# A change to a kernel

A Trainium2 kernel in Tile. Each change is traced through the code before it is run; then its result is given, and at the end why.

## The inputs

From the reference program:

~~~python
D_MODEL = 1024
BATCH = 1
SEQ = 1024
DEPTH = 1
GRID_W = 64
CTX_LEN = 256
D_MIX = D_MODEL
SSD_WIDTH = D_MIX // 2
SSD_HEADDIM = 64
SSD_HEADS = SSD_WIDTH // SSD_HEADDIM
SSD_GROUPS = 2
HEADS_PER_GROUP = SSD_HEADS // SSD_GROUPS
SSD_STATE = 128
SSD_CONV = 3
SSD_CHUNK = 128
XBC_WIDTH = SSD_WIDTH + 2 * SSD_GROUPS * SSD_STATE
FNET_WIDTH = D_MIX // 4
FNET_GROUPS = 4
FNET_GDIM = FNET_WIDTH // FNET_GROUPS
POOL_WINDOWS = (2, 4, 8, 16)
POOL_WIDTH = D_MIX // 4
POOL_GDIM = POOL_WIDTH // len(POOL_WINDOWS)
D_FF = 256 * ((8 * D_MODEL // 3 + 255) // 256)
FFN_CONV = 3
OFF_Z = 0
OFF_XBC = OFF_Z + SSD_WIDTH
OFF_DT = OFF_XBC + XBC_WIDTH
OFF_FNET = OFF_DT + 2 * SSD_HEADS
OFF_POOL = OFF_FNET + FNET_WIDTH
N_IN = OFF_POOL + POOL_WIDTH
ALPHA = (2.0 * DEPTH) ** 0.25
BETA = (8.0 * DEPTH) ** -0.25
EPS = 1e-6
kernel_name = "hybrid_ssd_fourier_pool_convffn_prefix"
~~~

## The kernel

This version passes the check below. Parts that the changes do not touch are left out, as marked.

~~~python
import math
from contextlib import ExitStack
import concourse.bass as bass
import concourse.tile as tile
from concourse import mybir
from concourse._compat import with_exitstack
F32 = mybir.dt.float32
F32R = mybir.dt.float32r
AF = mybir.ActivationFunctionType
ALU = mybir.AluOpType
PSUM = bass.MemoryType.PSUM
P = 128
D = 1024
T = 1024
NT = T // P
KD = D // P
NCTX = 256
DFF = 2816
NPAIR = DFF // P
ALPHA = 2.0 ** 0.25
EPS = 1e-6
def rev_ap(t, hi, n):
    a = t[:, hi : hi + 1]
    return bass.AP(a.tensor, a.offset, [list(a.ap[0]), [-1, n]])
# ... lines 25 to 30 left out
):
    nc = tc.nc
    V, S, G, TE = nc.vector, nc.scalar, nc.gpsimd, nc.tensor
# ... lines 34 to 36 left out
    cp = ctx.enter_context(tc.tile_pool(name="cp", bufs=1))
    hp = ctx.enter_context(tc.tile_pool(name="hp", bufs=1))
    psx = [None, None, None]
    def open_psum(na, nb):
        if psx[0] is not None:
            psx[0].close()
        psx[:] = ExitStack(), na, nb
        psx.append(psx[0].enter_context(tc.tile_pool(name=f"ps{na}", bufs=1, space=PSUM, reuse_waits="tile")))
    open_psum(3, 2)
    sm = ctx.enter_context(tc.tile_pool(name="sm", bufs=2))
    qp = ctx.enter_context(tc.tile_pool(name="qp", bufs=1))
    slx = ExitStack()
    sl = slx.enter_context(tc.tile_pool(name="sl", bufs=1))
    def psa(name):
        return psx[-1].tile([P, 1024], F32, tag="A", name=name, bufs=psx[1])
    def psb(name):
        return psx[-1].tile([P, 512], F32, tag="B", name=name, bufs=psx[2])
    def qt(tag, name, shape=(P, 1024), dt=F32):
        return qp.tile(list(shape), dt, tag=tag, name=name)
    rings = {"raw": ("wr0", "wr1"), "W": ("W0", "W1"), "EM": ("EM0", "EM1"), "wp": ("w0", "w1")}
    rings["EU"] = ("EM0", "q12", "EM1", "q13")
    turn = {}
    def ring(key, name, shape=(P, 1024), dt=F32):
        i = turn[key] = turn.get(key, -1) + 1
        return qt(rings[key][i % len(rings[key])], name, shape, dt)
    def half(tag, name, shape=(P, 512), dt=F32):
        return sl.tile(list(shape), dt, tag=tag, name=name, bufs=2)
    xr = {}
    def load_x(t):
        xr[t] = qt(f"q{t}", f"xr{t}")
        nc.sync.dma_start(xr[t], x[t * P : (t + 1) * P, :])
    load_x(0)
    ident = cp.tile([P, P], F32, name="ident")
    nc.sync.dma_start(ident, k_mat[:, 0, :])
    mat = sl.tile([P, 3, P], F32, name="mat")
# ... lines 72 to 76 left out
    for i, src in enumerate((c, c_ctx, ssd_conv_w, ssd_conv_b, ssd_norm_w, pool_scale, b_ada[:, 0:2048])):
# ... lines 78 to 88 left out
    col = cp.tile([P, 70], F32, name="col")
    V.tensor_copy(col, tp[:, :70])
    V.tensor_scalar(col[:, 62:70], col[:, 62:70], 1.0, None, op0=ALU.add)
    epsc = cp.tile([P, 1], F32, name="epsc")
    V.memset(epsc, EPS)
    sil = cp.tile([P, KD, 32], F32, tag="sil", name="sil")
# ... lines 95 to 97 left out
    def cw(tap, tl):
        return col[:, 16 + tap * 8 + tl : 17 + tap * 8 + tl]
    def cb(tl):
        return col[:, 40 + tl : 41 + tl]
    def htile(tag, name):
        return hp.tile([P, KD, 512], F32R, tag=tag, name=name)
    def newton(r, v, n, name):
        t = sm.tile([P, n], F32, tag=f"rt{n}", name=f"{name}_t")
        if n == 1:
            V.tensor_scalar(t, r, r, v, op0=ALU.mult, op1=ALU.mult)
            V.tensor_scalar(t, t, -0.5, 1.5, op0=ALU.mult, op1=ALU.add)
            q = sm.tile([P, n], F32, tag=f"rq{n}", name=f"{name}_q")
# ... lines 110 to 114 left out
        q = sm.tile([P, n], F32, tag=f"rq{n}", name=f"{name}_q")
        V.tensor_tensor(q, r, t, op=ALU.mult)
        return q
    def rstd(var, n, name, scale=1.0):
        v = sm.tile([P, n], F32, tag=f"rv{n}", name=f"{name}_v")
        V.tensor_scalar(v, var, scale, EPS, op0=ALU.mult, op1=ALU.add)
        s = sm.tile([P, n], F32, tag=f"rs{n}", name=f"{name}_s")
        S.activation(s, v, AF.Sqrt)
        r = sm.tile([P, n], F32, tag=f"rr{n}", name=f"{name}_r")
        V.reciprocal(r, s)
        return newton(r, v, n, name)
    def ln_stats(srcs, name):
        n = len(srcs)
        mv = sm.tile([P, n, 2], F32, tag=f"bmv{n}", name=f"{name}_mv")
        for i, src in enumerate(srcs):
            st = sm.tile([P, 2, 6], F32, tag="bst", name=f"{name}_st{i}")
# ... lines 131 to 134 left out
        nmr = sm.tile([P, n], F32, tag=f"nmr{n}", name=f"{name}_nmr")
# ... lines 136 to 139 left out
        return mv[:, :, 0], r, nmr
    def modulate(xns, c0, c1, sc, sh, hi, lo, tmps, lo_eng, name, via_act=False):
        n = len(xns)
        w, kk = n * P, 4 // n
# ... lines 144 to 165 left out
    def cycle(*items):
        st = [-1]
        def nxt():
            st[0] += 1
            return items[st[0] % len(items)]
        return nxt
    def split(raw, hi, lo, eng=None):
        S.activation(hi, raw, AF.Identity)
        return (eng or G).tensor_tensor(lo, raw, hi.bitcast(F32), op=ALU.subtract)
    ZW = 264
    def wraw(name):
        return ring("raw", name, [P, 4, ZW])
    wtags = cycle(("wh0", "wl0"), ("wh1", "wl1"))
    def wblock(c0, name, tags=None):
        raw = wraw(f"{name}_r")
        rv = raw[:].rearrange("p a b -> p (a b)")[:, 0:1024].rearrange("p (k n) -> p k n", n=P)
        nc.sync.dma_start(rv, w_in[:, c0 : c0 + P].rearrange("(k p) n -> p k n", p=P))
        th, tl = tags or wtags()
        wh, wl = qt(th, f"{name}_h", [P, KD, P], F32R), qt(tl, f"{name}_l", [P, KD, P], F32R)
        split(rv, wh[:], wl[:], V)
        return wh, wl
    def zload(j, q):
        raw = wraw(f"zb{j}{q}_r")
        rows = w_in[q * 512 : (q + 1) * 512, :].rearrange("(k p) n -> p k n", p=P)
        if j == 0:
            nc.sync.dma_start(raw[:, :, 0:16], rows[:, :, 1536:1552])
            nc.sync.dma_start(raw[:, :, 16:ZW], rows[:, :, 0:248])
        else:
            nc.sync.dma_start(raw, rows[:, :, 248:512])
        return raw
    def zsplit(j, q, raw, tags):
        wh, wl = qt(tags[0], f"zb{j}{q}_h", [P, 4, ZW], F32R), qt(tags[1], f"zb{j}{q}_l", [P, 4, ZW], F32R)
        split(raw[:], wh[:], wl[:], G if (j, q) == (1, 1) else V)
        return wh, wl
    wa = {}
    watag = cycle(*(f"q{i}" for i in range(8, 14)))
    def load_wa(qd):
        for kk in range(KD):
            if kk % 2 == 0:
                t = qt(watag(), f"wa{qd}{kk}", [P, 2, 2, 256])
            wa[qd, kk] = t[:, kk % 2]
            src = w_ada[kk * P : (kk + 1) * P, 0:2048].rearrange("p (s n) -> p s n", s=2)
            nc.sync.dma_start(wa[qd, kk], src[:, :, qd * 256 : qd * 256 + 256])
    zb = {}
    ztags = {(0, 0): ("wh0", "wl0"), (0, 1): ("wh1", "wl1"), (1, 0): ("X0", "X1"), (1, 1): ("X2", "X3")}
    def load_z(q):
        zr = [zload(j, q) for j in range(2)]
        for j in range(2):
            zb[j, q] = zsplit(j, q, zr[j], ztags[j, q])
# ... lines 215 to 227 left out
    ada1 = sl.tile([P, 2, 8, 2], F32, name="ada1")
# ... lines 229 to 244 left out
    def latents(gi, c0, c1):
        modulate([xr[4 * gi + i] for i in range(4)], c0, c1, lambda k: ada1[:, 1, k, 0:1], lambda k: ada1[:, 0, k, 0:1],
                 lambda a, b: hh[gi][:, a:b, :], lambda a, b: hl[gi][:, a:b, :], lambda: tmps()(), cycle(V), f"h{gi}")
    def norm(dst, src, mu, r, nmr, i, eng):
        if eng is S:
            S.activation(dst, src, AF.Identity, bias=nmr[:, i : i + 1], scale=r[:, i : i + 1])
        else:
            eng.tensor_scalar(dst, src, mu[:, i : i + 1], r[:, i : i + 1], op0=ALU.subtract, op1=ALU.mult)
# ... lines 253 to 255 left out
    def d3(name):
        return sl.tile([P, 10, 16], F32, name=name)
    dtr = sl.tile([P, 10, 16], F32, tag="dtr", name="dtr")
    zs = nc.dram_tensor("z_scratch", [T, 512], F32, kind="Internal").ap()
    def dt_perm(ap):
        return ap.rearrange("p (d g h) -> p d g h", d=2, g=2)
    def dt_out(tl):
        return dtr[:, tl, :].rearrange("p (g d h) -> p d g h", d=2, g=2)
    def zmm(pt, j, t, k, first, last):
        wh, wl = zb[j, k // 4]
        ah = hh[t // 4][:, k, (t % 4) * P : (t % 4 + 1) * P]
        al = hl[t // 4][:, k, (t % 4) * P : (t % 4 + 1) * P]
        for i, (a, b) in enumerate(((ah, wh), (ah, wl), (al, wh))):
            TE.matmul(pt[:, j * 512 : j * 512 + ZW], a, b[:, k % 4, :], start=first and i == 0, stop=last and i == 2)
    def z_out(t, pt):
        V.tensor_copy(dt_out(t), dt_perm(pt[:, 0:16]))
        zst = ring("EM", f"zst{t}", [P, 512])
        S.activation(zst[:, 0:248], pt[:, 16:ZW], AF.Silu)
        S.activation(zst[:, 248:512], pt[:, 512 : 512 + ZW], AF.Silu)
        nc.sync.dma_start(zs[t * P : (t + 1) * P, :], zst)
    ahead = [psa(f"pz{t}") for t in range(3)]
    def z_part(qd, ts):
        for t in ts:
            for j in range(2):
                for k in range(2 * qd, 2 * qd + 2):
                    zmm(ahead[t], j, t, k, k == 0, k == KD - 1)
# ... lines 282 to 295 left out
    def z_tile(t):
        pt = psa(f"pz{t}")
        for j in range(2):
            for k in range(KD):
                zmm(pt, j, t, k, k == 0, k == KD - 1)
        z_out(t, pt)
    z_tile(3)
    latents(1, 0, 8)
    adar = nc.dram_tensor("ada_scratch", [32, P], F32, kind="Internal").ap()
# ... lines 305 to 307 left out
    def ada_piece(i):
        j, kk, q = i // 16, (i % 16) // 2, i % 2
        o = 2048 + j * 2048 + q * 1024
        if i % 16 < 2:
            aacc[j, q] = qt(f"q{6 + q}", f"aacc{j}{q}")
            G.memset(aacc[j, q], 0.0)
            nc.sync.dma_start(aacc[j, q][0:1, :], b_ada[0:1, o : o + 1024])
        t = qt(ptags[i], f"wad{i}")
        nc.sync.dma_start(t, w_ada[kk * P : (kk + 1) * P, o : o + 1024])
        av = aacc[j, q][:]
        V.scalar_tensor_tensor(av, t, sil[:, kk, 0:1], av, op0=ALU.mult, op1=ALU.add)
    def ada_rows(j):
        assert npiece[0] >= 16 * (j + 1)
        pt = psb(f"pada{j}")
        arw = half("xw", f"arw{j}")
        for b in range(4):
            TE.matmul(pt[32 * b : 32 * b + 32, :], ones[:, 0:32], aacc[j, b // 2][:, (b % 2) * 512 : (b % 2) * 512 + 512],
                      start=True, stop=True)
        S.copy(arw, pt)
        for b in range(4):
            nc.sync.dma_start(adar[j * 16 + b * 4 : j * 16 + b * 4 + 4, :].rearrange("(o a) b -> o (a b)", o=1),
                              arw[32 * b : 32 * b + 1, :])
    npiece = [0]
    def pieces(n):
        for _ in range(n):
            if npiece[0] < 32:
                ada_piece(npiece[0])
                npiece[0] += 1
# ... lines 336 to 348 left out
    def proj_feat(w, pt, mids=()):
        mids = list(mids)
        wh, wl = w
        for k in range(KD):
            for i, (a, b) in enumerate(((wh, hh), (wh, hl), (wl, hh))):
                for q in range(2):
                    TE.matmul(pt[:, q * 512 : q * 512 + 512], a[:, k, :], b[q][:, k, :],
                              start=k == 0 and i == 0, stop=k == KD - 1 and i == 2)
            if k % 2 == 1 and mids:
                for f in mids.pop(0):
                    f()
    def proj_ctx(whk, wlk, pt):
        i = 0
        for k in range(KD):
            ch_, cl_ = hch[k // 4][:, k % 4, :], hcl[k // 4][:, k % 4, :]
            for a, b in ((whk(k), ch_), (whk(k), cl_), (wlk(k), ch_)):
                TE.matmul(pt[:, 0:NCTX], a, b, start=i == 0, stop=i == 23)
                i += 1
    def dt_ctx():
        pt = psb("pdtc")
        proj_ctx(lambda k: zb[0, k // 4][0][:, k % 4, 0:P], lambda k: zb[0, k // 4][1][:, k % 4, 0:P], pt)
        dct = half("xw", "dct", [P, NCTX])
        V.tensor_copy(dct[0:16, :], pt[0:16, 0:NCTX])
        return dct
    par = sl.tile([P, 40], F32, name="par")
# ... lines 374 to 377 left out
    pe = sl.tile([P, 2, 17], F32, name="pe")
    nc.sync.dma_start(pe, k_pool)
    parp = sl.tile([P, 32], F32, name="parp")
# ... lines 381 to 383 left out
    def b10(ap):
        return ap.unsqueeze(1).broadcast_to([P, 10, 16])
    dtv, etot, ecs, ncs, ldt = (d3(n) for n in ("dtv", "etot", "ecs", "ncs", "ldt"))
    nea = sl.tile([P, 16], F32, name="nea")
    wdec = sl.tile([P, 10, 16], F32, name="wdec")
    scr = nc.dram_tensor("cs_scratch", [P, P], F32, kind="Internal").ap()
    dts = {}
    def dsel(ap, d):
        return ap.rearrange("p (t d h) -> p t d h", d=2, h=4)[:, :, d, :]
    def dv(t, tl, d):
        return t[:, tl, :].rearrange("p (g d h) -> p g d h", g=2, d=2)[:, :, d, :]
# ... lines 395 to 420 left out
        S.activation(dt3, dt1, AF.Exp, scale=-1.0)
# ... lines 422 to 443 left out
    def decay_c():
        csf = dts["cs"].rearrange("p t n -> p (t n)")
        pt = psb("pcsT")
        TE.transpose(pt[:, 0:P], csf[:, 0:128], ident)
        csT = half("xw", "csT", [P, P])
        V.tensor_copy(csT, pt[:, 0:P])
        nc.sync.dma_start(scr, csT)
    blocks = [("B", 4), ("C", 6), ("B", 5), ("C", 7), ("x", 0), ("x", 1), ("x", 2), ("x", 3)]
    bT, cT, btok, xtok = [None] * 2, [None] * 2, [None] * 2, [None] * 4
    btc = sl.tile([P, 2, 256], F32, name="btc")
    xtc = [None]
    def xch(ch):
        return xtok[ch // 2][:, ch % 2, :]
    def conv1d(pt, n, tl, acc):
        S.activation(acc[:, 0:n], pt[:, 0:n], AF.Identity, bias=cb(tl), scale=cw(1, tl))
        V.scalar_tensor_tensor(acc[:, 1:n], pt[:, 0 : n - 1], cw(0, tl), acc[:, 1:n], op0=ALU.mult, op1=ALU.add)
        V.scalar_tensor_tensor(acc[:, 0 : n - 1], pt[:, 1:n], cw(2, tl), acc[:, 0 : n - 1], op0=ALU.mult, op1=ALU.add)
        S.activation(acc[:, 0:n], acc[:, 0:n], AF.Silu)
# ... lines 462 to 502 left out
    ms = nc.dram_tensor("m_scratch", [NT, P, 1024], F32, kind="Internal").ap()
    later = mybir.dt.uint32
    skip = sl.tile([P, NT, 8], F32, name="skip")
    below = sl.tile([P, P], F32, name="below")
    V.tensor_tensor(below, ones, tri_f, op=ALU.subtract)
    junk = sl.tile([P, P], F32, name="junk")
    def chunk_pre(ch, g):
# ... lines 510 to 512 left out
        gt = sl.tile([P, P], F32, tag="gt", name=f"gt{ch}{g}", bufs=2)
        V.tensor_copy(gt, pg[:, 0:P])
        gd = sm.tile([P, 1], F32, tag="gd", name=f"gd{ch}{g}")
# ... lines 516 to 520 left out
        E, U = eu[:, 0], eu[:, 1]
# ... lines 522 to 536 left out
    def pre(n):
        return [lambda a=pres.pop(0): chunk_pre(*a) for _ in range(min(n, len(pres)))]
    dct = [None]
    def dtc():
        dct[0] = dt_ctx()
# ... lines 542 to 557 left out
    ss = nc.dram_tensor("s_scratch", [NT, P, 2, 512], F32, kind="Internal").ap()
    def xweight(eng, src, tl, d, name):
        xw = half("xw", name, [P, 2, 256])
        eng.tensor_tensor(xw[:].rearrange("p g (h q) -> p g h q", q=64),
                          src.rearrange("p (g h q) -> p g h q", g=2, q=64),
                          dv(wdec, tl, d).unsqueeze(3).broadcast_to([P, 2, 4, 64]), op=ALU.mult)
        return xw
    stag = [cycle("q6", "q7"), cycle("q12", "q13")]
    state = [None, None]
    def init_state(d):
        pt = psb(f"pinit{d}")
        xw = [xweight(V if j else G, xtc[0][:, j, :], 8 + j, d, f"xwc{d}{j}") for j in range(2)]
        for g in range(2):
            for j in range(2):
                TE.matmul(pt[:, g * 256 : g * 256 + 256], btc[:, j, g * P : g * P + P], xw[j][:, g, :],
                          start=j == 0, stop=j == 1)
        state[d] = qt(stag[d](), f"st{d}_0", [P, 2, 256])
        S.copy(state[d], pt[:].rearrange("p (g n) -> p g n", g=2))
        nc.sync.dma_start(ss[7 * d][:, d, :], state[d][:].rearrange("p g n -> p (g n)"))
# ... lines 577 to 582 left out
        dst, src = qt(stag[d](), f"st{d}_{n + 1}", [P, 2, 256]), state[d]
# ... lines 584 to 589 left out
    def steps(n):
        return [lambda: state_step(n, 0), lambda: state_step(n, 1)]
    PQW = [None]
    def four_weights():
        pq = qt("q15", "PQW", [P, 768])
        G.memset(pq, 0.0)
        PQ = pq[:, 0:512].rearrange("p (j q n) -> p j q n", j=2, q=2)
# ... lines 597 to 614 left out
    def four_fold(j, f, tag):
# ... lines 616 to 625 left out
        for a, src, op in ((0, fe, ALU.add), (1, fe, ALU.subtract), (2, fo, ALU.subtract), (3, fo, ALU.add)):
# ... lines 627 to 631 left out
        ex = sm.tile([P, 4], F32, tag="fex", name=f"fex{j}")
# ... lines 633 to 638 left out
    def four_chan(j, f4t, ex):
        PQ = PQW[0][0]
# ... lines 641 to 649 left out
        yx = sm.tile([P, 3], F32, tag="fyx", name=f"fyx{j}")
# ... lines 651 to 655 left out
        py = psa(f"py{j}")
# ... lines 657 to 665 left out
        def strided(ap, first, step, n):
            a = ap[:, first : first + 1]
            return bass.AP(a.tensor, a.offset, [list(a.ap[0]), [step, n]])
# ... lines 669 to 679 left out
    W = T + 32
    def proj_p(j, w, mids):
        pt = psa(f"pp{j}")
        proj_feat(w, pt, mids)
        t = qt(f"q{8 + j}", f"pT{j}", [P, W])
        G.memset(t[:, 0:16], 0.0)
        G.memset(t[:, T + 16 : W], 0.0)
        S.copy(t[:, 16 : T + 16], pt)
        return t
    def pool_sums(j, p):
        def wt(name):
            return ring("W", f"{name}_{j}", [P, W])
        s2, s4 = wt("s2"), wt("s4")
# ... lines 693 to 706 left out
    def pool_res(j, p):
        for hf in range(2):
            r = slice(hf * 64, hf * 64 + 64)
            s = psums[j][hf]
            V.scalar_tensor_tensor(p[r, 24 : T + 8], s[r, 24 : T + 8], pe[r, j, 16:17], p[r, 24 : T + 8],
                                   op0=ALU.mult, op1=ALU.subtract)
            for a, b in ((16, 0), (T + 8, 8)):
                V.tensor_tensor(s[r, a : a + 8], s[r, a : a + 8], pe[r, j, b : b + 8], op=ALU.mult)
                V.tensor_tensor(p[r, a : a + 8], s[r, a : a + 8], p[r, a : a + 8], op=ALU.subtract)
    def pool_mix(j, p):
        pool_res(j, p)
        pw = PQW[0][1]
        pts = [psb(f"ppool{j}{q}") for q in range(2)]
        for q in range(2):
            TE.matmul(pts[q], pw[:, j, :], p[:, 16 + q * 512 : 528 + q * 512], start=True, stop=True)
        for q in range(2):
            S.activation(p[:, q * 512 : q * 512 + 512], pts[q], AF.Identity, scale=col[:, 52 + j : 53 + j])
# ... lines 724 to 728 left out
    def chunk_load(ch):
        M = ring("EM", f"M{ch}", [P, 8, P])
        nc.sync.dma_start(M[:].rearrange("p a b -> p (a b)"), ms[ch])
        st = ring("S", f"S{ch}", [P, 2, 512])
        nc.sync.dma_start(st, ss[ch])
        zz = half("bc", f"z{ch}")
        nc.sync.dma_start(zz, zs[ch * P : (ch + 1) * P, :])
        loads[ch] = M, st, zz
    rings["S"] = ("q10", "q11")
    rings["t1"] = ("q4",)
    def chunk_y(ch):
        l = slice(ch * P, ch * P + P)
        xt = xch(ch)
        M, st, zz = loads[ch]
        y = half("xw", f"y{ch}")
        G.tensor_tensor(y[:].rearrange("p (h q) -> p h q", q=64), xt.rearrange("p (h q) -> p h q", q=64),
                        skip[:, ch, :].unsqueeze(2).broadcast_to([P, 8, 64]), op=ALU.mult)
        t1 = ring("t1", f"t1_{ch}", [P, 2, 2, 256])
# ... lines 747 to 754 left out
        for i in range(8):
            TE.matmul(pd[:, i * 64 : i * 64 + 64], M[:, i, :], xt[:, i * 64 : i * 64 + 64], start=True, stop=True)
        for g in range(2):
            V.tensor_tensor(t1[:, g].rearrange("p d (h q) -> p (d h) q", q=64),
# ... lines 759 to 765 left out
        ssq = sm.tile([P, 2], F32, tag="ss", name=f"ss{ch}")
# ... lines 767 to 769 left out
        r = sm.tile([P, 2], F32, tag="sr", name=f"sr{ch}")
        S.activation(r, ssq, AF.Ln, bias=epsc, scale=1.0 / 256.0)
        S.activation(r, r, AF.Exp, scale=-0.5)
        return ch, y, yv, ssq, r
    def chunk_norm(ch, y, yv, ssq, r):
        v = sm.tile([P, 2], F32, tag="sv", name=f"sv{ch}")
        V.tensor_scalar(v, ssq, 1.0 / 256.0, EPS, op0=ALU.mult, op1=ALU.add)
        r = newton(r, v, 2, f"ssn{ch}")
        V.tensor_tensor(yv, yv, r.unsqueeze(2).broadcast_to([P, 2, 256]), op=ALU.mult)
    def chunk_out(ch, y, *_):
        py = psb(f"pyt{ch}")
        for k in range(4):
            TE.transpose(py[:, k * P : k * P + P], y[:, k * P : k * P + P], ident)
        if yT[ch // 2] is None:
            yT[ch // 2] = qt(ytag[ch // 2], f"yT{ch // 2}", [P, 4, 256])
        for k in range(4):
            S.activation(yT[ch // 2][:, k, (ch % 2) * P : (ch % 2) * P + P], py[:, k * P : k * P + P], AF.Identity,
                         scale=col[:, 48 + k : 49 + k])
    def Y(i):
        def f():
            if i > 0:
                chunk_norm(*lastc[0])
            if i < NT:
                cur = chunk_y(order[i])
            if i > 0:
                chunk_out(*lastc[0])
            if i < NT:
                lastc[0] = cur
            if i + 2 < NT:
                chunk_load(order[i + 2])
        return f
    KO = (0, 1, 2, 3, 4, 6, 5, 7)
    wotag = [("wh0", "wl0"), ("wh1", "wl1"), ("X2", "X3"), ("q6", "q15"), ("q14", "q1"), ("q0", "q12"), ("q8", "q9"),
             ("W0", "W1")]
    wo, g1b = {}, [None]
    def wo_prep(i):
        if i == 0:
            g1b[0] = qt("q5", "g1b")
            nc.sync.dma_start(g1b[0], adar[0:8, :].rearrange("a b -> (a b)").partition_broadcast(P))
        k = KO[i]
        raw = ring("raw", f"wor{k}")
        nc.sync.dma_start(raw, w_out[k * P : (k + 1) * P, :])
        (G if i % 2 else V).tensor_tensor(raw, raw, g1b[0], op=ALU.mult)
        wo[k] = qt(wotag[i][0], f"woh{k}", dt=F32R), qt(wotag[i][1], f"wol{k}", dt=F32R)
        split(raw[:], wo[k][0][:], wo[k][1][:], V if i % 2 else G)
    yh, yl = [None, None], [None, None]
    leng = cycle(G, V)
    def yhl():
        if yh[0] is None:
            for q in range(2):
                yh[q], yl[q] = htile(f"H{q}", f"yh{q}"), htile(f"H{2 + q}", f"yl{q}")
    def y_split(*prs):
        yhl()
        for pr in prs:
            q, s = pr // 2, slice((pr % 2) * 256, (pr % 2) * 256 + 256)
            split(yT[pr][:], yh[q][:, 0:4, s], yl[q][:, 0:4, s], leng())
    def fp_split(*js):
        yhl()
        for j in js:
            yy = (f0[0], f1[0], p0, p1)[j]
            for q in (1, 0):
                split(yy[:, q * 512 : q * 512 + 512], yh[q][:, 4 + j, :], yl[q][:, 4 + j, :], leng())
    xatag = ("X0", "EM0", "q7", "q13", "q3", "q2", "q4", "q5")
    xa = [None] * NT
    def out_mm(pt, t, k, first, last):
        q = t // 4
        a = yh[q][:, k, (t % 4) * P : (t % 4 + 1) * P]
        b = yl[q][:, k, (t % 4) * P : (t % 4 + 1) * P]
        for i, (u, v) in enumerate(((a, wo[k][0]), (a, wo[k][1]), (b, wo[k][0]))):
            for nb in range(2):
                TE.matmul(pt[:, nb * 512 : nb * 512 + 512], u, v[:, nb * 512 : nb * 512 + 512],
                          start=first and i == 0, stop=last and i == 2)
    def out_tiles(ts, mids={}):
        pts = [psa(f"pout{t}") for t in ts]
        for i, k in enumerate(KO):
            for f in mids.get(i, ()):
                f()
            for t, pt in zip(ts, pts):
                out_mm(pt, t, k, i == 0, i == KD - 1)
        for t, pt in zip(ts, pts):
            xa[t] = qt(xatag[t], f"xa{t}")
            nc.sync.dma_start(xa[t], x[t * P : (t + 1) * P, :])
            V.scalar_tensor_tensor(xa[t], xa[t], ALPHA, pt, op0=ALU.mult, op1=ALU.add)
# ... lines 853 to 892 left out
    post = ctx.enter_context(tc.tile_pool(name="post", bufs=1, reuse_waits="tile"))
    lng = qt("EM1", "ln1g")
    nc.sync.dma_start(lng, ln1_g[0].partition_broadcast(P))
    lnb = post.tile([P, D], F32, tag="p1", name="ln1b")
    nc.sync.dma_start(lnb, ln1_b[0].partition_broadcast(P))
    a2r = post.tile([16, P], F32, tag="p2", name="a2r")
    nc.sync.dma_start(a2r, adar[8:24, :])
    xd = nc.dram_tensor("x_scratch", [T, D], F32, kind="Internal").ap()
    xnc = cycle(lambda n: qt("q10", n), lambda n: qt("q11", n), lambda n: post.tile([P, D], F32, tag="p0", name=n))
    def post1(t):
        st = ln_stats([xa[t]], f"pn1_{t}")
        V.scalar_tensor_tensor(xa[t], xa[t], st[0], lng, op0=ALU.subtract, op1=ALU.mult)
        V.scalar_tensor_tensor(xa[t], xa[t], st[1], lnb, op0=ALU.mult, op1=ALU.add)
        nc.sync.dma_start(xd[t * P : (t + 1) * P, :], xa[t])
        st = ln_stats([xa[t]], f"ln2_{t}")
        xn = xnc()(f"xn{t}")
        norm(xn, xa[t], *st, 0, V if t < 2 else S)
        return xn
    h2h, h2l = [None, None], [None, None]
    rings["ht2"] = ("wr0", "wr1")
    httmp = cycle(lambda: qt("X1", "h2t", [P, 512]), lambda: post.tile([P, 512], F32, tag="p3", name="h2t"))
    ht4 = cycle(*[lambda g=g: qt(g, "h2t", [P, 512]) for g in ("wr0", "wr1", "X1")], lambda: post.tile([P, 512], F32, tag="p3", name="h2t"))
    def post2(ts, xns):
        q = ts[0] // 4
        if h2h[q] is None:
            h2h[q], h2l[q] = htile(f"H{q}", f"h2h{q}"), htile(f"H{2 + q}", f"h2l{q}")
        o = (min(ts) % 4) * P
        xs = [xn for _, xn in sorted(zip(ts, xns), key=lambda a: a[0])]
        modulate(xs, 0, 8, lambda k: ada2[:, 8 + k : 9 + k], lambda k: ada2[:, k : k + 1],
                 lambda a, b: h2h[q][:, a:b, o : o + 2 * P], lambda a, b: h2l[q][:, a:b, o : o + 2 * P],
                 lambda: (ht4 if ts[0] > 4 else httmp)()(),
                 cycle(G) if ts[0] > 1 else cycle(G, V), f"h2_{ts[0]}", 2 if ts[0] == 1 else 1)
# ... lines 925 to 927 left out
    ada2 = cp.tile([P, 16], F32, name="ada2")
# ... lines 929 to 934 left out
    post2((7, 6), n76)
    n32 = post1(3), post1(2)
    post2((5, 4), n54)
    out_tiles((1,))
    n1 = post1(1)
    out_tiles((0,))
    KS, PS = 3, 5
    KD0 = KD - 2 * KS
    K2, K1 = KD0, KD - KS
    chan = [(n // 2) + (n % 2) * NPAIR for n in range(2 * NPAIR)]
    utags = cycle(("wh0", "wl0"), ("wh1", "wl1"))
    anchor = [None]
    def up_raw(ct):
        raw = ring("ht2", f"wur{ct}", [P, KD, P])
        nc.sync.dma_start(raw, w_up[:, ct * P : (ct + 1) * P].rearrange("(k p) n -> p k n", p=P))
        return raw
    def up_split(ct, raw):
        th, tl = utags()
        wh, wl = qt(th, f"wuh{ct}", [P, KD, P], F32R), qt(tl, f"wul{ct}", [P, KD, P], F32R)
        anchor[0] = split(raw[:], wh[:], wl[:])
        return wh, wl
    def up_weights(n):
        return up_split(chan[n], up_raw(chan[n]))
    cvtag = cycle("p0", "p1", "p2")
    def cvt(name, shape=(P, T)):
        return post.tile(list(shape), F32, tag=cvtag(), name=name)
    ffc = cp.tile([P, 440], F32, tag="sil", name="ffc")
    ffr = post.tile([110, 4, P], F32, tag="p2", name="ffr")
    cwv = ffn_conv_w[0].rearrange("a b (i n) -> (a b i) n", n=P)
    for j in range(3):
        nc.sync.dma_start(ffr[:, j, :], cwv[j * 110 : j * 110 + 110, :])
    nc.sync.dma_start(ffr[0:66, 3, :], cwv[330:396, :])
    nc.sync.dma_start(ffr[66:110, 3, :], ffn_conv_b[0].rearrange("(i n) -> i n", n=P))
    taps = [(dy, dx) for dy in (-1, 0, 1) for dx in (-1, 0, 1) if (dy, dx) != (0, 0)]
    units = []
    seen = set()
    def down_unit(u):
        group, t, nb = u
        xt = post.tile([P, 512], F32, tag="xt", name=f"xt{group[0][0]}_{t}_{nb}", bufs=3)
        xs = xd[t * P : (t + 1) * P, nb * 512 : nb * 512 + 512]
        nc.sync.dma_start(xt, xs)
        pt = psb(f"pdn{group[0][0]}_{t}_{nb}")
        n = 3 * len(group)
        i = 0
        for _, gh, gl, wd in group:
            a, b = gh[:, t * P : (t + 1) * P], gl[:, t * P : (t + 1) * P]
            for u_, v_ in ((a, 0), (a, 1), (b, 0)):
                TE.matmul(pt, u_, wd[nb][:, v_, :], start=i == 0, stop=i == n - 1)
                i += 1
        if (t, nb) in seen:
            V.tensor_tensor(xt, xt, pt, op=ALU.add)
        else:
            V.scalar_tensor_tensor(xt, xt, ALPHA, pt, op0=ALU.mult, op1=ALU.add)
            seen.add((t, nb))
        nc.sync.dma_start(xs, xt)
    lastv = [None]
    def conv2d(pt, ct, rows, acc=None):
        before = lastv[0] if acc is None else None
        if acc is None:
            acc = cvt(f"cv2_{ct}")
        pv = pt[:].rearrange("p (r w) -> p r w", w=64)
        av = acc[:].rearrange("p (r w) -> p r w", w=64)
        for a, b in rows:
            S.activation(acc[:, a * 64 : b * 64], pt[:, a * 64 : b * 64], AF.Identity, bias=ffc[:, 396 + ct : 397 + ct],
                         scale=ffc[:, 176 + ct : 177 + ct])
            for i, (dy, dx) in enumerate(taps):
                w = (dy + 1) * 3 + dx + 1
                r0, r1 = max(a, -dy), min(b, 16 - max(0, dy))
                c0, c1 = max(0, -dx), 64 - max(0, dx)
                dst = av[:, r0:r1, c0:c1]
                with tc.issue_after(before.ins) if before and i == 0 else ExitStack():
                    last = V.scalar_tensor_tensor(dst, pv[:, r0 + dy : r1 + dy, c0 + dx : c1 + dx],
                                                  ffc[:, w * 44 + ct : w * 44 + ct + 1], dst, op0=ALU.mult, op1=ALU.add)
        lastv[0] = last
        return acc
    def up_half(pt, w, q):
        for k in range(KD):
            for j, (a, b) in enumerate(((w[0], h2h), (w[0], h2l), (w[1], h2h))):
                TE.matmul(pt[:, q * 512 : q * 512 + 512], a[:, k, :], b[q][:, k, :],
                          start=k == 0 and j == 0, stop=k == KD - 1 and j == 2)
    def slot():
        if units:
            down_unit(units.pop(0))
    wu = {0: up_weights(0), 1: up_weights(1)}
    n0 = post1(0)
# ... lines 1020 to 1022 left out
    ctx.enter_context(psx[0])
    utags = cycle(("q6", "q15"), ("wh0", "wl0"), ("wh1", "wl1"))
    wu[2] = up_weights(2)
    first = [psa(f"pu_{n}") for n in range(3)]
# ... lines 1027 to 1034 left out
    post2((1, 0), (n1, n0))
    begun = conv2d(first[0], chan[0], [(9, 16)])
    g2b = post.tile([P, D], F32, tag="p3", name="g2b")
    nc.sync.dma_start(g2b, adar[24:32, :].rearrange("a b -> (a b)").partition_broadcast(P))
    utags = cycle(("wh0", "wl0"), ("wh1", "wl1"))
    TTAG = iter(("q0", "q1", "q8", "q9", "q12", "q14", "q2", "q3", "q4"))
    Tt = [[qt(next(TTAG), f"T{j}_{k}", [P, 2, 512], F32R) for k in range(KS)] for j in (1, 2, 3)]
    t4r = [qt("q13", "t4r0", [P, 2, 512]), qt("EM0", "t4r1", [P, 512])]
    eng = cycle(V)
    def t4raw(k):
        return t4r[0][:, k, :] if k < 2 else t4r[1][:]
    def combine(k):
        ta, b22 = qt("q5", f"ta{k}", [P, 2, 512]), qt("q7", f"tb{k}", [P, 512])
        def whole(dst, q, kt):
            eng().tensor_tensor(dst, h2h[q][:, kt, :].bitcast(F32), h2l[q][:, kt, :].bitcast(F32), op=ALU.add)
        b11, b12, b21 = ta[:, 0, :], ta[:, 1, :], t4raw(k)
        whole(b11, 0, K1 + k)
        whole(b12, 1, K1 + k)
        whole(b22, 1, K2 + k)
        whole(b21, 0, K2 + k)
        eng().tensor_tensor(b11, b12, b11, op=ALU.subtract)
        eng().tensor_tensor(b12, b22, b12, op=ALU.subtract)
        eng().tensor_tensor(b22, b22, b11, op=ALU.subtract)
        eng().tensor_tensor(b21, b21, b22, op=ALU.subtract)
        for j, src in ((0, b11), (1, b22), (2, b12)):
            split(src, Tt[j][k][:, 0, :], Tt[j][k][:, 1, :], eng())
    def last_t4():
        for k in range(KS):
            split(t4raw(k), h2h[1][:, K1 + k, :], h2l[1][:, K1 + k, :], eng())
    STAG = ("q5", "q7", "q13", "EM0")
    vw, gw, sw, raws = {}, {}, {}, {}
    def pair_raw(i):
        raws[i] = up_raw(chan[2 * i]), up_raw(chan[2 * i + 1])
    def pair_value(i):
        vw[i] = up_split(chan[2 * i], raws[i][0])
    def split_s(i, j, src):
        split(src, sw[i][j][:, 0], sw[i][j][:, 1])
    def pair_sums(i):
        v, g = raws[i]
        sw[i] = {j: qt(STAG[j - 1], f"S{j}_{i}", [P, 2, KS, P], F32R) for j in range(1, 5)}
        a11, a12, a21, a22 = v[:, K1 : K1 + KS, :], v[:, K2 : K2 + KS, :], g[:, K1 : K1 + KS, :], g[:, K2 : K2 + KS, :]
        G.tensor_tensor(a21, a21, a22, op=ALU.add)
        G.tensor_tensor(a11, a21, a11, op=ALU.subtract)
        split_s(i, 2, a11)
        split_s(i, 1, a21)
        G.tensor_tensor(a12, a12, a11, op=ALU.subtract)
        split_s(i, 4, a12)
        G.tensor_tensor(a11, a22, a11, op=ALU.subtract)
        split_s(i, 3, a11)
    def pair_gate(i):
        n = KD - KS
        wh, wl = qt("X0", f"gwh{i}", [P, n, P], F32R), qt("EM1", f"gwl{i}", [P, n, P], F32R)
        g = raws.pop(i)[1]
        split(g[:, 0:n, :], wh[:], wl[:])
        gw[i] = wh, wl
    def mm(dst, a, b, start=False):
        n = len(a)
        for k in range(n):
            for j, (u, w) in enumerate(((0, 0), (0, 1), (1, 0))):
                TE.matmul(dst, a[k][u], b[k][w], start=start and k == 0 and j == 0, stop=k == n - 1 and j == 2,
                          skip_group_check=True)
    def wk(w, k0, n=KS):
        return [(w[0][:, k, :], w[1][:, k, :]) for k in range(k0, k0 + n)]
    def sk(i, j):
        return [(sw[i][j][:, 0, k, :], sw[i][j][:, 1, k, :]) for k in range(KS)]
    def hk(q, k0, n=KS):
        return [(h2h[q][:, k, :], h2l[q][:, k, :]) for k in range(k0, k0 + n)]
    def tk(j):
        return [(t[:, 0, :], t[:, 1, :]) for t in Tt[j - 1]]
    pv, pq = {}, {}
    def first_product(i):
        pv[i] = psa(f"pu{chan[2 * i]}")
        X, Z = pv[i][:, 0:512], pv[i][:, 512:1024]
        mm(X, wk(vw[i], K1), hk(0, K1), True)
        S.copy(Z, X)
    def pair(i, mid):
        if i not in pv:
            first_product(i)
        X, Z = pv[i][:, 0:512], pv[i][:, 512:1024]
        mm(X, wk(vw[i], K2), hk(0, K2))
        slot()
        mm(Z, sk(i, 2), tk(2))
        pq[i] = psa(f"pu{chan[2 * i + 1]}")
        Y, W_ = pq[i][:, 0:512], pq[i][:, 512:1024]
        S.copy(Y, Z)
        mm(X, wk(vw[i], 0, KD0), hk(0, 0, KD0))
        slot()
        p7 = psb(f"p7_{i}")
        mm(p7, sk(i, 3), tk(3), True)
        s7 = post.tile([P, 512], F32, tag="s7", name=f"s7_{i}")
        S.copy(s7, p7)
        slot()
        mm(Z, sk(i, 1), tk(1))
        seed = S.copy(W_, Z)
        with tc.issue_after(seed.ins):
            down_split()
        slot()
        if i + 1 < NPAIR:
            pair_value(i + 1)
        mm(Y, wk(gw[i], K2), hk(1, K1))
        mm(Z, sk(i, 4), hk(1, K2))
        if i + 1 < NPAIR:
            pair_sums(i + 1)
        mm(Z, wk(vw[i], 0, KD0), hk(1, 0, KD0))
        slot()
        acc_v = conv2d(pv[i], chan[2 * i], [(0, 16)])
        mid()
        if i + 1 < NPAIR:
            first_product(i + 1)
        slot()
        mm(Y, wk(gw[i], 0, KD0), hk(0, 0, KD0))
        slot()
        mm(W_, wk(gw[i], 0, KD0), hk(1, 0, KD0))
        if i + 1 < NPAIR:
            pair_gate(i + 1)
        slot()
        pqv = pq[i][:].rearrange("p (a n) -> p a n", a=2)
        V.tensor_tensor(pqv, pqv, s7.unsqueeze(1).broadcast_to([P, 2, 512]), op=ALU.add)
        return acc_v
    gtags = [("X1", "X2"), ("X3", "q6"), ("q10", "q11")]
    WDT = ("q15", "W0", "W1", None)
    wdn = [0]
    gates, wds = {}, {}
    half_done = []
    def down_raw(i, nb, tag=0):
        s = slice(nb * 512, nb * 512 + 512)
        raw = post.tile([P, 512], F32, tag="wdr", name=f"wdr{i}_{nb}", bufs=2)
        nc.sync.dma_start(raw, w_down[i * P : (i + 1) * P, s])
        G.tensor_tensor(raw, raw, g2b[:, s], op=ALU.mult)
        half_done.append((i, nb, tag, raw))
    def down_split():
        for i, nb, tag, raw in half_done:
            if tag == 0:
                tag = WDT[wdn[0] % 4]
                wdn[0] += 1
            name = f"wd{i}_{nb}"
            wd = qt(tag, name, [P, 2, 512], F32R) if tag else post.tile([P, 2, 512], F32R, tag="wd3", name=name)
            split(raw, wd[:, 0, :], wd[:, 1, :])
            wds.setdefault(i, {})[nb] = wd
        half_done.clear()
    def down_weights(i, nb, tag=0):
        down_raw(i, nb, tag)
        down_split()
    def gated(i, acc_v, acc, parts=2, tags=None):
        tg = tags or gtags[i % 3]
        gh, gl = qt(tg[0], f"gh{i}", dt=F32R), qt(tg[1], f"gl{i}", dt=F32R)
        for h in range(parts):
            s = slice(h * T // parts, (h + 1) * T // parts)
            S.activation(acc[:, s], acc[:, s], AF.Gelu_apprx_tanh)
            G.tensor_tensor(acc[:, s], acc[:, s], acc_v[:, s], op=ALU.mult)
            split(acc[:, s], gh[:, s], gl[:, s])
        gates[i] = gh, gl
    LASTG = NPAIR - 4
    accs_ = {}
    def between(i):
        j = i - 1
        if j < 0:
            return
        gated(j, *accs_.pop(j))
        if j < LASTG:
            if j % 2 == 1:
                grp = [(m, *gates[m], wds[m]) for m in (j - 1, j)]
                units.extend((grp, t, nb) for nb in range(2) for t in range(NT))
                for m in (j - 1, j):
                    down_raw(m, 1)
            else:
                for m in (j, j + 1):
                    down_raw(m, 0)
        else:
            for m in {LASTG: (0,), LASTG + 1: (1,)}.get(j, ()):
                down_raw(LASTG, m)
                down_raw(LASTG + 1, m)
    for i in range(NPAIR):
        if i < PS:
            for n in (2 * i, 2 * i + 1):
                if n > 1 and n + 1 < 2 * PS:
                    wu[n + 1] = up_weights(n + 1)
                if n == 2 * PS - 1:
                    pair_raw(PS)
                    pair_value(PS)
                ct = chan[n]
                w = wu.pop(n)
                if n < 3:
                    pt = first[n]
                    up_half(pt, w, 0)
                else:
                    pt = psa(f"pu{ct}")
                    for k in range(KD):
                        for j, (a, b) in enumerate(((w[0], h2h), (w[0], h2l), (w[1], h2h))):
                            for q in range(2):
                                TE.matmul(pt[:, q * 512 : q * 512 + 512], a[:, k, :], b[q][:, k, :],
                                          start=k == 0 and j == 0, stop=k == KD - 1 and j == 2)
                        if k % 2 == 1:
                            slot()
                acc = conv2d(pt, ct, [(0, 9)], begun) if n == 0 else conv2d(pt, ct, [(0, 16)])
                if n % 2 == 0:
                    acc_v = acc
            down_split()
            between(i)
            if 0 < i <= KS:
                with tc.issue_after(lastv[0].ins):
                    combine(i - 1)
            if i == PS - 1:
                last_t4()
                pair_sums(PS)
                pair_gate(PS)
        else:
            if i + 1 < NPAIR:
                pair_raw(i + 1)
            acc_v = pair(i, lambda: between(i))
            acc = conv2d(pq[i], chan[2 * i + 1], [(0, 16)] if i < NPAIR - 1 else [(0, 8), (8, 16)])
        accs_[i] = acc_v, acc
    lng, lnb = ring("ht2", "ln2g"), ring("ht2", "ln2b")
    nc.sync.dma_start(lng, ln2_g[0].partition_broadcast(P))
    nc.sync.dma_start(lnb, ln2_b[0].partition_broadcast(P))
    for u in units:
        down_unit(u)
    for t, tag in enumerate(STAG + ("X0", "EM1", "q4", "wh0")):
        xa[t] = qt(tag, f"xl{t}")
        nc.sync.dma_start(xa[t], xd[t * P : (t + 1) * P, :])
    down_split()
    LT = iter(("q0", "q1", "q8", "q9"))
    for m in range(LASTG + 2, NPAIR):
        for nb in range(2):
            down_weights(m, nb, next(LT))
    gated(NPAIR - 1, *accs_.pop(NPAIR - 1), tags=("q12", "q14"))
    group = [(m, *gates[m], wds[m]) for m in range(LASTG, NPAIR)]
    NG = len(group)
    accs = {}
    def last_mm(t, a, b):
        for nb in range(2):
            s = slice(nb * 512, nb * 512 + 512)
            for m in range(a, b):
                _, gh, gl, wd = group[m]
                u, v = gh[:, t * P : (t + 1) * P], gl[:, t * P : (t + 1) * P]
                for i, (u_, v_) in enumerate(((u, 0), (u, 1), (v, 0))):
                    TE.matmul(accs[t][nb], u_, wd[nb][:, v_, :], start=t < NHALF and m == 0 and i == 0,
                              stop=m == NG - 1 and i == 2, skip_group_check=t >= NHALF)
    def last_acc(t, one):
        if one:
            pt = psa(f"pl{t}")
            accs[t] = pt[:, 0:512], pt[:, 512:1024], pt
        else:
            accs[t] = psb(f"pl{t}0"), psb(f"pl{t}1"), None
        if t >= NHALF:
            for p_, s in parts_of(t):
                S.copy(p_, xa[t][:, s])
    def parts_of(t, halves=False):
        if accs[t][2] is None or halves:
            return [(accs[t][nb], slice(nb * 512, nb * 512 + 512)) for nb in range(2)]
        return [(accs[t][2], slice(0, D))]
    NHALF = 4
    def post_sum(t):
        for p_, s in parts_of(t):
            V.tensor_tensor(xa[t][:, s], xa[t][:, s], p_, op=ALU.add)
    def post_early(t):
        z = xa[t]
        sc = cvt(f"lnsc{t}")
        acc2 = sm.tile([P, 2], F32, tag="lnacc", name=f"lnacc{t}")
        S.activation(sc, z, AF.Identity, accum_out=acc2[:, 0:1])
        nmu = sm.tile([P, 1], F32, tag="nmu", name=f"nmu{t}")
        V.tensor_scalar(nmu, acc2[:, 0:1], -1.0 / D, None, op0=ALU.mult)
        S.activation(sc, z, AF.Square, bias=nmu, accum_out=acc2[:, 1:2])
        r = rstd(acc2[:, 1:2], 1, f"pn2_{t}", scale=1.0 / D)
        nmr = sm.tile([P, 1], F32, tag="nmr1", name=f"nmr{t}")
        V.tensor_scalar(nmr, nmu, r, None, op0=ALU.mult)
        S.activation(z, z, AF.Identity, bias=nmr, scale=r)
        G.tensor_tensor(z, z, lng, op=ALU.mult)
        G.tensor_tensor(z, z, lnb, op=ALU.add)
        nc.sync.dma_start(out[0, t * P : (t + 1) * P, :], z)
    def post_late(t):
        z = xa[t]
        mv = sm.tile([P, 2], F32, tag="bmv1", name=f"pn2_{t}_mv")
        st = sm.tile([P, 2, 6], F32, tag="bst", name=f"pn2_{t}_st")
        for nb in range(2):
            V.bn_stats(st[:, nb, :], accs[t][nb])
        V.bn_aggr(mv, st)
        r = rstd(mv[:, 1:2], 1, f"pn2_{t}")
        for p_, s in parts_of(t, t == NT - 1):
            V.scalar_tensor_tensor(p_, p_, mv[:, 0:1], lng[:, s], op0=ALU.subtract, op1=ALU.mult)
            V.scalar_tensor_tensor(xa[t][:, s], p_, r, lnb[:, s], op0=ALU.mult, op1=ALU.add)
            nc.sync.dma_start(out[0, t * P : (t + 1) * P, s], xa[t][:, s])
# ... lines 1317 to 1360 left out
_INS = ["x", "c", "ctx", "c_ctx", "w_ada", "b_ada", "w_in", "ssd_conv_w", "ssd_conv_b", "ssd_dt_bias", "ssd_a_log",
        "ssd_d", "ssd_norm_w", "fnet_w", "pool_w", "pool_scale", "w_out", "ln1_g", "ln1_b", "ffn_w_up", "ffn_conv_w",
        "ffn_conv_b", "ffn_w_down", "ln2_g", "ln2_b"]
_CONSTS = ["k_mat", "k_dft", "k_c64", "k_pool"]
_OUTS = [((1, T, D), "float32")]
def kernel(**inputs):
# ... lines 1367 to 1374 left out
    for name in _INS + _CONSTS:
        a = _np.ascontiguousarray(cst[name] if name in cst else inputs[name])
        arrays[f"in_{name}_dram"] = a
        args.append(nc.dram_tensor(f"in_{name}_dram", a.shape, _mybir.dt.from_np(a.dtype), kind="ExternalInput").ap())
    for i, (shape, dtype) in enumerate(_OUTS):
        dt = _mybir.dt.from_np(_np.dtype(dtype))
        args.append(nc.dram_tensor(f"out_{i}_dram", shape, dt, kind="ExternalOutput").ap())
# ... lines 1382 to 1387 left out
~~~

## The check

Each version is built for the chip and then run in the instruction-level simulator with its race detector on. The run must end, and the outputs must be finite and agree with the reference within bounds. A version can fail by a data race, a semaphore race, a deadlock, NaN or inf, wrong values, a read of memory that it has not written, or a refusal by the build. The simulator fills memory that was never written with NaN and refuses most reads of bytes that still belong to an earlier tile. Tile gives a tile its slot at its first write; tiles of one tag take their slots in the order in which the code first writes them, while other ready work may be reordered; a deadlock over slots is found when the kernel is built. The race detector takes semaphore waits and drains, with what follows from them, as order. Queue order serves between TensorE's matmuls and transposes, except in the row-tile case below; on another engine it does not order a compute instruction's write after an earlier compute instruction's read, whatever the distance. It also counts as data races, when nothing orders them, two engines on one PSUM bank and 32-partition quadrant, reads included; two matmuls from different row tiles of one tiling mode into one bank and quadrant; and two Pool instructions in which different Q7 cores both read or both write the same 16 partitions, the cores being counted from each operand's start partition. A wait on an engine's compute instruction covers its earlier compute instructions. Most reads of SBUF or PSUM bytes last written under another tensor's name are refused, padding included.

## Change 1, to the kernel above

~~~diff
--- before.py
+++ after.py
@@ -938,7 +938,7 @@
     out_tiles((1,))
     n1 = post1(1)
     out_tiles((0,))
-    KS, PS = 3, 5
+    KS, PS, TS = 3, 7, 3
     KD0 = KD - 2 * KS
     K2, K1 = KD0, KD - KS
     chan = [(n // 2) + (n % 2) * NPAIR for n in range(2 * NPAIR)]
@@ -968,11 +968,20 @@
     taps = [(dy, dx) for dy in (-1, 0, 1) for dx in (-1, 0, 1) if (dy, dx) != (0, 0)]
     units = []
     seen = set()
+    loaded = {}
+    def down_load(u):
+        group, t, nb = u
+        key = group[0][0], t, nb
+        if key not in loaded:
+            loaded[key] = post.tile([P, 512], F32, tag="xt", name=f"xt{group[0][0]}_{t}_{nb}", bufs=5)
+            nc.sync.dma_start(loaded[key], xd[t * P : (t + 1) * P, nb * 512 : nb * 512 + 512])
+        return loaded[key]
     def down_unit(u):
         group, t, nb = u
-        xt = post.tile([P, 512], F32, tag="xt", name=f"xt{group[0][0]}_{t}_{nb}", bufs=3)
+        xt = down_load(u)
+        for v in units[:3]:
+            down_load(v)
         xs = xd[t * P : (t + 1) * P, nb * 512 : nb * 512 + 512]
-        nc.sync.dma_start(xt, xs)
         pt = psb(f"pdn{group[0][0]}_{t}_{nb}")
         n = 3 * len(group)
         i = 0
@@ -1039,12 +1048,12 @@
     utags = cycle(("wh0", "wl0"), ("wh1", "wl1"))
     TTAG = iter(("q0", "q1", "q8", "q9", "q12", "q14", "q2", "q3", "q4"))
     Tt = [[qt(next(TTAG), f"T{j}_{k}", [P, 2, 512], F32R) for k in range(KS)] for j in (1, 2, 3)]
-    t4r = [qt("q13", "t4r0", [P, 2, 512]), qt("EM0", "t4r1", [P, 512])]
+    t4r, tb = qt("q13", "t4r", [P, 2, 512]), qt("q7", "tb", [P, 2, 512])
     eng = cycle(V)
     def t4raw(k):
-        return t4r[0][:, k, :] if k < 2 else t4r[1][:]
+        return t4r[:, k, :] if k < 2 else tb[:, 1, :]
     def combine(k):
-        ta, b22 = qt("q5", f"ta{k}", [P, 2, 512]), qt("q7", f"tb{k}", [P, 512])
+        ta, b22 = qt("q5", f"ta{k}", [P, 2, 512]), tb[:, 0, :]
         def whole(dst, q, kt):
             eng().tensor_tensor(dst, h2h[q][:, kt, :].bitcast(F32), h2l[q][:, kt, :].bitcast(F32), op=ALU.add)
         b11, b12, b21 = ta[:, 0, :], ta[:, 1, :], t4raw(k)
@@ -1061,30 +1070,34 @@
     def last_t4():
         for k in range(KS):
             split(t4raw(k), h2h[1][:, K1 + k, :], h2l[1][:, K1 + k, :], eng())
-    STAG = ("q5", "q7", "q13", "EM0")
+    STAG = ("q5", "q7", "q13")
     vw, gw, sw, raws = {}, {}, {}, {}
-    def pair_raw(i):
-        raws[i] = up_raw(chan[2 * i]), up_raw(chan[2 * i + 1])
+    def pair_raw(i, j):
+        raws.setdefault(i, [None, None])[j] = up_raw(chan[2 * i + j])
     def pair_value(i):
         vw[i] = up_split(chan[2 * i], raws[i][0])
-    def split_s(i, j, src):
-        split(src, sw[i][j][:, 0], sw[i][j][:, 1])
+    def gsplit(src, hi, lo):
+        G.tensor_scalar(hi, src, 1.0, None, op0=ALU.mult)
+        G.tensor_tensor(lo, src, hi.bitcast(F32), op=ALU.subtract)
     def pair_sums(i):
         v, g = raws[i]
-        sw[i] = {j: qt(STAG[j - 1], f"S{j}_{i}", [P, 2, KS, P], F32R) for j in range(1, 5)}
+        s1, s2, s3 = [qt(tag, f"S{j}_{i}", [P, 8, P], F32R) for j, tag in enumerate(STAG)]
+        sw[i] = {j: [(t[:, k, :], t[:, 3 + k, :]) for k in range(KS)] for j, t in ((1, s1), (2, s2), (3, s3))}
+        sw[i][4] = [(s1[:, 6, :], s3[:, 6, :]), (s1[:, 7, :], s3[:, 7, :]), (s2[:, 6, :], s2[:, 7, :])]
         a11, a12, a21, a22 = v[:, K1 : K1 + KS, :], v[:, K2 : K2 + KS, :], g[:, K1 : K1 + KS, :], g[:, K2 : K2 + KS, :]
         G.tensor_tensor(a21, a21, a22, op=ALU.add)
         G.tensor_tensor(a11, a21, a11, op=ALU.subtract)
-        split_s(i, 2, a11)
-        split_s(i, 1, a21)
+        gsplit(a11, s2[:, 0:3, :], s2[:, 3:6, :])
+        gsplit(a21, s1[:, 0:3, :], s1[:, 3:6, :])
         G.tensor_tensor(a12, a12, a11, op=ALU.subtract)
-        split_s(i, 4, a12)
+        gsplit(a12[:, 0:2, :], s1[:, 6:8, :], s3[:, 6:8, :])
+        gsplit(a12[:, 2:3, :], s2[:, 6:7, :], s2[:, 7:8, :])
         G.tensor_tensor(a11, a22, a11, op=ALU.subtract)
-        split_s(i, 3, a11)
+        gsplit(a11, s3[:, 0:3, :], s3[:, 3:6, :])
     def pair_gate(i):
         n = KD - KS
         wh, wl = qt("X0", f"gwh{i}", [P, n, P], F32R), qt("EM1", f"gwl{i}", [P, n, P], F32R)
-        g = raws.pop(i)[1]
+        g = raws[i][1]
         split(g[:, 0:n, :], wh[:], wl[:])
         gw[i] = wh, wl
     def mm(dst, a, b, start=False):
@@ -1096,7 +1109,7 @@
     def wk(w, k0, n=KS):
         return [(w[0][:, k, :], w[1][:, k, :]) for k in range(k0, k0 + n)]
     def sk(i, j):
-        return [(sw[i][j][:, 0, k, :], sw[i][j][:, 1, k, :]) for k in range(KS)]
+        return sw[i][j]
     def hk(q, k0, n=KS):
         return [(h2h[q][:, k, :], h2l[q][:, k, :]) for k in range(k0, k0 + n)]
     def tk(j):
@@ -1108,51 +1121,55 @@
         mm(X, wk(vw[i], K1), hk(0, K1), True)
         S.copy(Z, X)
     def pair(i, mid):
+        more = i + 1 < NPAIR
         if i not in pv:
             first_product(i)
         X, Z = pv[i][:, 0:512], pv[i][:, 512:1024]
         mm(X, wk(vw[i], K2), hk(0, K2))
+        mm(X, wk(vw[i], 0, KD0), hk(0, 0, KD0))
         slot()
         mm(Z, sk(i, 2), tk(2))
         pq[i] = psa(f"pu{chan[2 * i + 1]}")
         Y, W_ = pq[i][:, 0:512], pq[i][:, 512:1024]
         S.copy(Y, Z)
-        mm(X, wk(vw[i], 0, KD0), hk(0, 0, KD0))
         slot()
         p7 = psb(f"p7_{i}")
         mm(p7, sk(i, 3), tk(3), True)
         s7 = post.tile([P, 512], F32, tag="s7", name=f"s7_{i}")
         S.copy(s7, p7)
+        if more:
+            pair_value(i + 1)
         slot()
         mm(Z, sk(i, 1), tk(1))
         seed = S.copy(W_, Z)
         with tc.issue_after(seed.ins):
             down_split()
+        mid()
         slot()
-        if i + 1 < NPAIR:
-            pair_value(i + 1)
         mm(Y, wk(gw[i], K2), hk(1, K1))
+        slot()
         mm(Z, sk(i, 4), hk(1, K2))
-        if i + 1 < NPAIR:
-            pair_sums(i + 1)
         mm(Z, wk(vw[i], 0, KD0), hk(1, 0, KD0))
         slot()
         acc_v = conv2d(pv[i], chan[2 * i], [(0, 16)])
-        mid()
-        if i + 1 < NPAIR:
+        if more:
+            pair_sums(i + 1)
+            if i + 2 < NPAIR:
+                pair_raw(i + 2, 0)
             first_product(i + 1)
         slot()
         mm(Y, wk(gw[i], 0, KD0), hk(0, 0, KD0))
         slot()
         mm(W_, wk(gw[i], 0, KD0), hk(1, 0, KD0))
-        if i + 1 < NPAIR:
+        if more:
             pair_gate(i + 1)
-        slot()
+            if i + 2 < NPAIR:
+                pair_raw(i + 2, 1)
         pqv = pq[i][:].rearrange("p (a n) -> p a n", a=2)
         V.tensor_tensor(pqv, pqv, s7.unsqueeze(1).broadcast_to([P, 2, 512]), op=ALU.add)
         return acc_v
     gtags = [("X1", "X2"), ("X3", "q6"), ("q10", "q11")]
-    WDT = ("q15", "W0", "W1", None)
+    WDT = ("q15", "W0", "W1", "EM0")
     wdn = [0]
     gates, wds = {}, {}
     half_done = []
@@ -1210,7 +1227,8 @@
                 if n > 1 and n + 1 < 2 * PS:
                     wu[n + 1] = up_weights(n + 1)
                 if n == 2 * PS - 1:
-                    pair_raw(PS)
+                    pair_raw(PS, 0)
+                    pair_raw(PS, 1)
                     pair_value(PS)
                 ct = chan[n]
                 w = wu.pop(n)
@@ -1231,16 +1249,16 @@
                     acc_v = acc
             down_split()
             between(i)
-            if 0 < i <= KS:
+            if TS <= i < TS + KS:
                 with tc.issue_after(lastv[0].ins):
-                    combine(i - 1)
+                    combine(i - TS)
             if i == PS - 1:
                 last_t4()
                 pair_sums(PS)
+                pair_raw(PS + 1, 0)
                 pair_gate(PS)
+                pair_raw(PS + 1, 1)
         else:
-            if i + 1 < NPAIR:
-                pair_raw(i + 1)
             acc_v = pair(i, lambda: between(i))
             acc = conv2d(pq[i], chan[2 * i + 1], [(0, 16)] if i < NPAIR - 1 else [(0, 8), (8, 16)])
         accs_[i] = acc_v, acc
@@ -1249,7 +1267,7 @@
     nc.sync.dma_start(lnb, ln2_b[0].partition_broadcast(P))
     for u in units:
         down_unit(u)
-    for t, tag in enumerate(STAG + ("X0", "EM1", "q4", "wh0")):
+    for t, tag in enumerate(STAG + ("EM0", "X0", "EM1", "q4", "wh0")):
         xa[t] = qt(tag, f"xl{t}")
         nc.sync.dma_start(xa[t], xd[t * P : (t + 1) * P, :])
     down_split()
~~~

### Trace

1. Hunks, in order.
- `PS` goes from 5 to 7, and `TS = 3` is new.
- `down_load` prefetches up to three `xt` tiles. Tag `xt` goes from 3 to 5 buffers, with reads of DRAM `xd`.
- `t4r1` leaves `EM0` for half of `tb` on `q7`.
- `STAG` drops `EM0`. The four S tiles become three `[P, 8, P]` tiles, split on Pool by `gsplit`.
- `pair_raw` takes one half at a time on ring `wr0`/`wr1`.
- `pair` is reordered: `mid()`, `pair_value`, `pair_sums` and the slots move.
- `WDT[3]` goes from `None` (post tag `wd3`) to `"EM0"`.
- The combines move to i = 3, 4, 5.
- The final x loads list `STAG + ("EM0", "X0", "EM1", "q4", "wh0")`.

2. Space. `xt` adds 2 × 2048 bytes to `post`. Tag `wd3`, 2·512·4 = 4096 bytes, goes away. The net is 0. An S tile is 8·128·4 = 4096 bytes, and `tb` is 4096; each matches its q slot.

3. Can a prefetch read `xd` before the previous group's store to the same rows? A group has 16 units, `nb` outer and `t` inner. The same (t, nb) recurs 16 units later, and the prefetch runs 3 ahead, so the store 16 back is already traced and the load depends on it. The key holds `group[0][0]`, so a later group gets a fresh load. At most the current tile and three prefetched ones are wanted at once, against 5 buffers. In the tail loop `units[:3]` repeats the same keys, which `if key not in loaded` skips. This closes.

4. T matrices. `combine(0..2)` runs at i = 3, 4, 5. `t4raw(2)` is `tb[:, 1, :]`, written by `whole(b21, ...)` in `combine(2)`. b22 is `tb[:, 0, :]`, a disjoint half. `last_t4` at i = 6 reads all three, and `pair_sums(7)` is traced after it and then takes q5, q7 and q13. Every half is written before its read.

5. S packing. `s1` rows 0-5 hold product 1. Rows 6-7 of `s1` are the hi of the first two k of product 4, and rows 6-7 of `s3` are their lo. `s2` rows 6 and 7 hold hi and lo of k = 2. `sw[i][4]` pairs (s1,6)/(s3,6), (s1,7)/(s3,7) and (s2,6)/(s2,7), which matches. `a11` is overwritten only after `a12` used it and after product 2 was split. Both operands of `gsplit` lie in SBUF on partitions 0-127, legal for Pool. Each core works on its own 16 partitions there, and the F32R output was already written by Pool in `lo`.

6. PSUM algebra in `pair`. `first_product` fills X and copies it to Z. Moving `mm(X, wk(vw[i], 0, KD0), ...)` earlier touches only X, and Y is seeded from Z. Z accumulates onto data copied by ScalarE. The Trainium skill (PSUM) says such writes leave the `has_written` bits alone; the seeding copies themselves are unchanged. The sums are the same.

7. Raw ring. At PS the sequence is v7, g7, v8, g8. v8 reuses v7's slot after `pair_value(7)` and `pair_sums(7)`; g8 follows `pair_gate(7)`. Inside pair i come value(i+1), sums(i+1), raw(i+2,0), gate(i+1), raw(i+2,1). Each reuse follows every traced reader. The guard `i + 2 < NPAIR` stops at 21.

8. Slots and units. Group (4,5) gets 16 units at i = 6. Pair 7 has 8 slots, 3 before `down_split` and 5 after. The first 3 use `nb = 0`, already split, and the other 5 as well. Pair 8 takes 3 of `nb = 1`, then splits wd6_0 and wd7_0 over finished tiles. Then `between(8)` calls `gated(7)` with 5 units of group (4,5) still to come. gates[7] shares `gtags[1]` with gates[4]. Is that a cycle? Those 5 units need wd4_1/wd5_1, gates[4], gates[5], `xt` and a B tile, none of which needs gh7. The first write of gh7 merely waits. It closes as a delay.

9. `WDT` at the tail, counted. `between(i)` for j = 0..17 queues two tiles each: 36. j = 18 queues (18,0) and (19,0), indices 36 and 37, on q15 and W0. j = 19 queues (18,1) and (19,1), indices 38 and 39, on W1 and `WDT[39 % 4]` = `EM0`. Pair 21's `down_split` writes them. So wd19_1 lies in `EM0`. Its readers are in `group = [... for m in range(LASTG, NPAIR)]`, that is `last_mm` for every t, with `nb = 1`.

10. The final loads run before any `last_mm`: t = 0, 1, 2 on q5, q7, q13, and t = 3 on `EM0`. `qt` has one buffer, so xl3's DMA can be issued only when wd19_1 is released, after the last `last_mm` of all eight t. Before the change the fourth wd tile was in `wd3` and `EM0` held an S tile dead after pair 21. Now the two lifetimes overlap.

11. Does a delayed xl3 close a cycle, or only wait as gh7 did? `post_sum(3)` reads `xa[3]`, and until it runs the accumulators of t = 3 stay held. Each t takes two 2 KiB banks, as one A or two Bs, and PSUM has 8 banks, so four t fit. With t = 3 held, 4, 5 and 6 fill the rest, and the eighth t needs one released. `post_late(4)` needs `rstd` tiles `rv1`, `rs1`, `rr1` from `sm`, the same tags as `post_early(3)`. Tiles of one tag are first written in code order, so if `post_early(3)` is traced first, `post_late(4)` waits behind it. `post_early(3)` waits for xl3, xl3 for wd19_1, wd19_1 for `last_mm(7)`, and `last_mm(7)` for a PSUM slot. That is a closed cycle.

12. The order of t is in left-out lines 1317-1360. An order that takes t = 3 last, or an unseen drain of its accumulators, would open the cycle. The printed `parts_of(t, t == NT - 1)` treats t = 7 as the tail tile, and `t < NHALF` marks t = 3 as an early one. The cycle is therefore the likely reading.

13. Weighing. The prefetch, S packing, raw ring and PSUM reordering close. What remains is the `EM0` tag, held by a weight tile that all final products read and asked for by the x tile of t = 3 ahead of them. Slot cycles are found when the kernel is built, ahead of any numeric fault. The forecast is a deadlock over slots, with some doubt left for the unseen tile order.

Verdict before the run: it deadlocks (chance of passing: 17 in 100).

### Result

The version deadlocked.

~~~text
DeadlockException: Deadlock detected!
Tile xl3_9616 (needed by I-9617, InstDMACopy from kernel.py::1272) is waiting for a slot of tag 'EM0' of pool 'qp' (bufs=1); all of that tag's slots are held by wd19_1_9527.
Tile pl7_9843 (needed by I-9844, InstTensorCopy from kernel.py::1299) is waiting for a slot of tag 'A' of pool 'ps3' (bufs=3); all of that tag's slots are held by pl3_9700, pl4_9744, pl5_9776.
Tile pn2_6_mv_9978 (needed by I-9982, InstBNStatsAggregate from kernel.py::1329) is waiting for a slot of tag 'bmv1' of pool 'sm' (bufs=2); all of that tag's slots are held by pn2_4_mv_9892, pn2_5_mv_9935.
If the tiles on a line above must be live at the same time, raise bufs= for their tag or give some of them another tag.
  line 1400, in kernel: with _tile.TileContext(nc) as tc:
~~~

## Trying a fix

Steps 9 to 11 found this fault: xl3 asks for `EM0` (bufs=1) while wd19_1 holds it; pl7 then waits behind pl3, pl4 and pl5, and pn2_6_mv behind pn2_4_mv and pn2_5_mv. xl3 needs a tag outside the final product's operands; `wl0` is one.

~~~diff
--- before.py
+++ after.py
@@ -1268,5 +1268,5 @@
     for u in units:
         down_unit(u)
-    for t, tag in enumerate(STAG + ("EM0", "X0", "EM1", "q4", "wh0")):
+    for t, tag in enumerate(STAG + ("wl0", "X0", "EM1", "q4", "wh0")):
         xa[t] = qt(tag, f"xl{t}")
         nc.sync.dma_start(xa[t], xd[t * P : (t + 1) * P, :])
~~~

After `utags` is reset come 11 `up_weights` splits and 15 `pair_value` splits, so vw[21] lies on `wh1`/`wl1` and vw[20] was the last on `wl0`. It is dead before the final loads, and its slot holds 4096 bytes. No printed tail tile uses `wl0`, so xl3 can load and pl3 drain. No space is added. Risks are a left-out line that takes `wl0`, and a race or wrong value in the reordered pairs that the deadlock hid. Chance of passing: 82 in 100.

The patched version passed the check.

The run confirms that moving `xl3` to `wl0` removes the cycle. It does not test other tags, nor was the patched version run on a chip. The patch cures the fault for the check and gives up no part of the change. The forecast's "its slot holds 4096 bytes" is too low: `zsplit` puts a `[P, 4, ZW]` tile there, 4 · 264 · 4 = 4224 bytes, so `xl3` still fits. `q3`, last read in pair 21, is another candidate.

## Why change 1 failed

The deciding rule, one live tile per slot with `bufs=1`, comes from the message and the code: a new tile takes the slot only after the old one's last reader, so the build deadlocks when that reader in turn waits for something that needs the new tile. Here `wd19_1` is kept by `last_mm(7)`, which waits for an accumulator slot that is freed only after `xl3` is loaded. The passing kernel had `None` as the fourth `WDT` entry, hence tag `wd3`, and `EM0` held only an S tile, last read in pair 21. Nothing in the final product then kept that slot.

On a chip. The build stops while the instructions are being ordered, so no program exists and nothing reaches a chip.

The trace in hindsight. The verdict before the run was right, and steps 9 to 11 decided it. Step 11's link through `rv1`, `rs1`, `rr1` is consistent with the held `bmv1` tiles, though the message names only `bmv1`. Step 12 rested on left-out lines for the order of t; the message settles that doubt, since the accumulators of t = 3 are held while those of t = 7 wait. The patched version bears out, for the check, the closures of steps 3 to 8, whose lines it shares unchanged.

To carry over. When a rotating tag list gains a slot that a later loop also names, count which tile the rotation leaves there at the end, and check whether its last reader depends on the new tile that waits for the slot.
